# Transformer block with four token mixers and a gated convolutional FFN

A Trainium2 kernel in Tile, and a series of changes to it. Each change is traced through the code, then its result is given.

The kernel runs S = 2048 tokens in NB = 4 blocks of TB = 512. Projections, three recurrent mixers (`group_gdn`, `group_hg`, `group_gla`) and a softmax attention (`fox`) are generators, and `weave` always steps the stream with the lowest `at`, so yield sizes and paces fix the order in which instructions are traced. Intermediate results pass through DRAM scratch such as `p_scr`, `lv_scr`, `x2_scr` and `a_scr`, and a load waits only for stores traced before it. The projections' matrix products use high and low F32R parts summed in PSUM. For blocks 2 and 3 of the up projection, and for the down projection, seven-product block schemes (`pair_up`, `phase_down`) keep shared operands in SBUF tiles whose slots are reused by tag.

## The inputs

The reference program's inputs, by name, type and shape:

~~~text
x: float32 [1, 2048, 1024]
norm1_g: float32 [1, 1024]
w_in: float32 [1, 1024, 3612]
fox_qn_g: float32 [1, 64]
fox_kn_g: float32 [1, 64]
fox_b_f: float32 [1, 4]
fox_on_g: float32 [1, 64]
gdn_conv_w: float32 [1, 4, 768]
gdn_a_log: float32 [1, 4]
gdn_dt_bias: float32 [1, 4]
gdn_on_g: float32 [1, 64]
hg_lb: float32 [1, 256]
hg_on_g: float32 [1, 64]
gla_w_gk: float32 [1, 16, 128]
gla_b_gk: float32 [1, 128]
gla_on_g: float32 [1, 64]
w_out: float32 [1, 1024, 1024]
norm2_g: float32 [1, 1024]
w_up: float32 [1, 1024, 5632]
ffn_conv_w: float32 [1, 3, 5632]
ffn_conv_b: float32 [1, 5632]
w_down: float32 [1, 2816, 1024]
~~~

## The kernel

This version passes the check below. Parts that the changes do not touch are left out, as marked.

~~~python
from contextlib import ExitStack, nullcontext
from itertools import islice
import numpy as np
import concourse.bass as bass
import concourse.tile as tile
from concourse import mybir
from concourse._compat import with_exitstack
F32 = mybir.dt.float32
F32R = mybir.dt.float32r
U8 = mybir.dt.uint8
AF = mybir.ActivationFunctionType
ALU = mybir.AluOpType
AX = mybir.AxisListType
PSUM = bass.MemoryType.PSUM
DRAM = bass.MemoryType.DRAM
S = 2048
D = 1024
KT = D // 128
DFF = 2816
NF = DFF // 128
NB = 4
TB = 512
EPS = 1e-6
BIG = 2.0 ** 60
NEG = -1e30
AHEAD = 20000
N_DENSE, UP_CUT = 26, 16
AT_GDN, AT_HG, AT_GLA = (8, 0.84), (15, 1.11), (15, 1.13)
PACE_FOX = 0.6e-3
V_STEPS, OUT_DELAY = 1, 4
PACE_FOX2 = 1.4
FOX_A = 9
FM_SMALL, FM_FQ, FM_FK, FM_GQ, FM_GK, FM_GV, FM_GZ = 0, 1, 3, 5, 7, 9, 11
FM_HQ, FM_HF, FM_HG, FM_LQ, FM_LK, FM_LG = 13, 15, 17, 19, 20, 21
N_FM = 23
P_G, P_HF, P_HQ, P_LQ, P_LK, P_GATE, N_P = 0, 6, 8, 10, 11, 12, 18
TM_FV, TM_HI, TM_LV = 0, 1, 2
C_G1, C_G2, C_CONV, C_QN, C_KN, C_FON, C_GON, C_HON, C_LON = 0, 8, 16, 40, 41, 42, 43, 44, 45
C_LB, C_LBIAS, C_SBIAS, C_ALOG, C_SIGN = 46, 48, 49, 50, 51
N_COLS = 52
K_BLK2, K_STRICT, K_INCL, K_M16, K_M32, K_SCAN, K_DIAG = 0, 128, 192, 256, 320, 384, 896
N_CST = 1024
LV = (1, 2, 4, 8, 16)
def f32(ap):
    return ap.bitcast(F32)
class Stream:
    def __init__(self, runs, at, period, pace):
        self.runs, self.at, self.period, self.pace, self.start = runs, at, period, pace, at
    def step(self):
        size = next(self.runs[0], self)
        if size is not self:
            self.at += self.pace * (size or 1)
            return
        self.runs = self.runs[1:]
        self.start += self.period
        self.at = max(self.at, self.start)
def weave(streams, leads=None):
    while any(s.runs for s in leads or streams):
        min((s for s in streams if s.runs), key=lambda s: s.at).step()
class Kernel:
    def __init__(self, ctx, tc, ins, out):
        self.ctx, self.tc, self.nc, self.i, self.out = ctx, tc, tc.nc, ins, out
        self.h2, self.cols_tok, self.acc = [None] * NB, [None] * NB, [None] * NB
        self.fox_done, self.fox_early, self.fox_late, self.big = 0, ExitStack(), ExitStack(), None
    def pool(self, ctx, name, bufs, **k):
        return ctx.enter_context(self.tc.tile_pool(name=name, bufs=bufs, **k))
    def w4(self, *shape, dt=F32):
        return self.p4.tile([128, *shape], dt, name="w4")
    def w2(self, *shape, dt=F32):
        return self.p2.tile([128, *(shape or (TB,))], dt, name="w2")
    def wl(self, *shape):
        return self.pl.tile([128, *shape], F32, name="wl")
    def wx(self, *shape):
        return self.px.tile([128, *shape], F32, name="wx")
    def wt(self, *shape):
        return self.pt.tile([128, *(shape or (TB,))], F32, name="wt")
    def wg(self, *shape):
        return self.pg.tile([128, *(shape or (TB,))], F32, name="wg")
# ... lines 79 to 102 left out
    def constants(self):
        nc, pool = self.nc, self.const
        self.eps = pool.tile([128, 1], F32, name="eps")
        nc.vector.memset(self.eps, EPS)
        self.ident = pool.tile([128, 128], F32, name="ident")
        nc.sync.dma_start(out=self.ident, in_=self.i["ident"])
        self.ones = pool.tile([128, 128], F32, name="ones")
        nc.vector.memset(self.ones, 1.0)
        self.cols = pool.tile([128, N_COLS], F32, name="cols")
# ... lines 112 to 114 left out
    def head_norm(self, small, o, on, n, sq):
        nc = self.nc
        nc.scalar.activation(out=sq, in_=o, func=AF.Square)
        ss = small.tile([128, n * 4], F32, name="nss")
# ... lines 119 to 123 left out
    def phase_mix(self):
# ... lines 125 to 127 left out
        with mixers as ctx:
# ... lines 129 to 140 left out
            cst = self.cst_p.tile([128, N_CST], F32, name="cst")
            nc.sync.dma_start(out=cst, in_=self.i["cst"])
            self.cst = cst
            self.lvmask = self.cst_p.tile([128, 5, 128], U8, name="lvmask")
# ... lines 145 to 147 left out
            self.wgk = self.cst_p.tile([16, 128], F32, name="wgk")
            nc.sync.dma_start(out=self.wgk, in_=self.i["wgk"])
            self.mix_state()
            with dense as ctx:
# ... lines 152 to 155 left out
                self.ps_mm = right("ps_mm", 3, space=PSUM)
                mix = [Stream([f(b) for b in range(NB)], at, N_DENSE, pace) for f, at, pace in (
                    (self.group_gdn, *AT_GDN), (self.group_hg, *AT_HG), (self.group_gla, *AT_GLA))]
                proj = Stream([self.in_proj(b) for b in range(NB)], 0, 0, 1)
                weave([*mix, proj], [proj])
            self.fox_pools()
            weave([*mix, self.fox_stream], mix)
    def k(self, c, n):
        return self.cst[:, c:c + n]
# ... lines 165 to 169 left out
    def mix_state(self):
        nc, p = self.nc, self.cst_p
        self.nega = p.tile([128, 1], F32, name="nega")
        nc.scalar.activation(out=self.nega, in_=self.col(C_ALOG), func=AF.Exp)
        self.sbias = p.tile([128, 1], F32, name="sbias")
        nc.vector.tensor_tensor(out=self.sbias, in0=self.col(C_SBIAS), in1=self.col(C_SIGN), op=ALU.mult)
        lb = p.tile([128, 2], F32, name="lb")
        e = p.tile([128, 2], F32, name="lb_e")
        nc.vector.tensor_tensor(out=e, in0=self.cols[:, C_LB:C_LB + 2], in1=self.cols[:, C_LB:C_LB + 2], op=ALU.subtract)
        nc.scalar.activation(out=e, in_=e, func=AF.Exp)
        r = p.tile([128, 2], F32, name="lb_r")
# ... lines 181 to 183 left out
        self.lb_1m = p.tile([128, 2], F32, name="lb_1m")
        nc.vector.tensor_scalar(out=self.lb_1m, in0=lb, scalar1=-1.0, scalar2=1.0, op0=ALU.mult, op1=ALU.add)
        self.lb_l1m = p.tile([128, 2], F32, name="lb_l1m")
        nc.vector.tensor_scalar(out=self.lb_l1m, in0=self.lb_1m, scalar1=2.0 ** -63, scalar2=None, op0=ALU.max)
        nc.scalar.activation(out=self.lb_l1m, in_=self.lb_l1m, func=AF.Ln)
        self.lb_ln = p.tile([128, 2], F32, name="lb_ln")
        nc.vector.tensor_scalar(out=self.lb_ln, in0=lb, scalar1=2.0 ** -63, scalar2=None, op0=ALU.max)
        nc.scalar.activation(out=self.lb_ln, in_=self.lb_ln, func=AF.Ln)
        z = p.tile([128, 2], F32, name="lb_z")
        nc.vector.tensor_scalar(out=z, in0=lb, scalar1=0.0, scalar2=-1e38, op0=ALU.is_le, op1=ALU.mult)
        nc.vector.tensor_tensor(out=self.lb_ln, in0=self.lb_ln, in1=z, op=ALU.add)
        self.gS = p.tile([128, 2, 128], F32, name="gS")
        self.hS = p.tile([128, 2, 128], F32, name="hS")
        self.lS = p.tile([128, 1, 256], F32, name="lS")
        self.AT = [p.tile([128, 3 - nt, 4, 128], F32, name=f"AT{nt}") for nt in (1, 2)]
        for t in (self.gS, self.hS, self.lS, *self.AT):
            nc.gpsimd.memset(t, 0.0)
        self.carry = p.tile([128, 1], F32, name="carry")
        nc.vector.memset(self.carry, 0.0)
    def block_stats(self, b):
        nc = self.nc
        s2 = self.sm.tile([128, 4, 2], F32, name="xs2")
        for tt in range(4):
            rows = slice(b * TB + tt * 128, b * TB + (tt + 1) * 128)
            for n in range(2):
                with self.first():
                    xt = self.wp.tile([128, TB], F32, name="w_raw", bufs=2)
# ... lines 211 to 213 left out
        ss = self.sm.tile([128, 4], F32, name="xss")
        nc.vector.tensor_reduce(out=ss, in_=s2, axis=AX.X, op=ALU.add)
        self.rsqrt(ss, ss, 1.0 / D)
        ps = self.ps.tile([128, TB], F32, name="ps")
# ... lines 218 to 220 left out
        self.rr = self.hp.tile([128, TB], F32, name="rr")
        nc.scalar.copy(out=self.rr, in_=ps)
        yield
    def first_block(self):
        nc = self.nc
        ps = self.ps.tile([128, TB], F32, name="ps")
# ... lines 227 to 239 left out
        self.rr = self.hp.tile([128, TB], F32, name="rr")
        self.rsqrt(self.rr, ps, 1.0 / D)
        return xs
    def block_h(self, b, xs=None):
# ... lines 244 to 246 left out
        for k in range(KT):
# ... lines 248 to 253 left out
            hi = self.hp.tile([128, TB], F32R, name=f"h_hi{k}")
            lo = self.hp.tile([128, TB], F32R, name=f"h_lo{k}")
# ... lines 256 to 263 left out
    def first(self):
        return self.tc.high_priority(offset=AHEAD)
    def load_half(self, src):
        with self.first():
            raw = self.wp.tile([128, TB], F32, name="w_raw", bufs=2)
            self.nc.sync.dma_start(out=raw, in_=src)
            hi = self.wp.tile([128, TB], F32R, name="w_hi")
            lo = self.wp.tile([128, TB], F32R, name="w_lo")
# ... lines 272 to 276 left out
    def proj_fm(self, t):
        w = self.load_w(self.i["w_fm"][t])
        ps = self.ps_mm.tile([128, TB], F32, name="ps_mm")
        for k in range(KT):
            self.mm3(ps, *w(k, 128), self.h_hi[k], self.h_lo[k], k == 0, k == KT - 1)
            if k % 2 and k < KT - 1:
                yield 0.25
        return ps
    def proj_tm(self, t, consume):
        mm = self.nc.tensor.matmul
        ps = [self.ps_mm.tile([128, 2, 256], F32, name="ps_mm") for _ in range(2)]
        for kk in range(4):
            hi, lo = self.load_half(self.i["w_tm"][t, kk])
            for tt in range(4):
                o = ps[tt // 2][:, tt % 2]
                ts = slice(tt * 128, (tt + 1) * 128)
                for k in (2 * kk, 2 * kk + 1):
                    s = slice(k % 2 * 256, k % 2 * 256 + 256)
                    mm(o, self.h_hi[k][:, ts], hi[:, s], start=(k == 0 and tt % 2 == 0), stop=False,
                       skip_group_check=True)
                    mm(o, self.h_hi[k][:, ts], lo[:, s], start=False, stop=False, skip_group_check=True)
                    mm(o, self.h_lo[k][:, ts], hi[:, s], start=False, stop=(k == KT - 1), skip_group_check=True)
                if tt % 2 and 2 * kk + tt // 2 < 6:
                    yield 0.125
        for tt in range(4):
            consume(tt, ps[tt // 2][:, tt % 2])
    def in_proj(self, b):
        nc = self.nc
        bs = slice(b * TB, (b + 1) * TB)
        with self.first():
            self.block_h(b, self.first_block() if b == 0 else None)
            for _ in self.small_gates(b):
                pass
        stats = self.block_stats(b + 1) if b < NB - 1 else iter(())
        def put(t, slot, scale=None, gate=None):
            next(stats, None)
            ps = yield from self.proj_fm(t)
            with self.first():
                o = self.w2()
                if gate is not None:
                    tmp = self.w2()
                    self.silu(o, ps, tmp, gate)
                elif scale is not None:
                    nc.scalar.activation(out=o, in_=ps, func=AF.Copy, scale=scale)
                else:
                    nc.scalar.copy(out=o, in_=ps)
                nc.sync.dma_start(out=self.p_scr[slot, :, bs], in_=o)
        def put_v(t, w):
            def consume(tt, ps):
                with self.first():
                    o = self.w2(256)
                    nc.scalar.copy(out=o, in_=ps)
                    nc.sync.dma_start(out=self.lv_scr[w, b, :, tt], in_=o)
            yield from self.proj_tm(t, consume)
        yield
        for j in range(6):
            yield from put(FM_GQ + j, P_G + j)
            yield 0.25
        for j in range(2):
            yield from put(FM_HF + j, P_HF + j)
            yield 0.25
        for j in range(2):
            yield from put(FM_HQ + j, P_HQ + j, gate=0.125)
            yield 0.25
        yield from put_v(TM_HI, 0)
        yield 0.25
        yield from put(FM_LQ, P_LQ, scale=32.0 ** -0.5)
        yield 0.25
        yield from put(FM_LK, P_LK)
        yield 0.25
        yield from put_v(TM_LV, 1)
        yield 0.25
        fox = self.group_fox(b)
        for n, (t, c) in enumerate(((FM_GZ, C_GON), (FM_HG, C_HON), (FM_LG, C_LON))):
            for j in range(2):
                if n + j:
                    for size in fox:
                        yield size or 0.25
                        if not size:
                            break
                yield from put(t + j, P_GATE + 2 * n + j, gate=self.col(c))
                yield 0.25
        assert next(fox, self) is self
    def small_gates(self, b):
        nc = self.nc
# ... lines 362 to 371 left out
        G = z
# ... lines 373 to 378 left out
        cols = self.cols_tok[b] = self.sm.tile([128, 2, 4, 4], F32, name="cols_tok")
        for w, (t, r) in enumerate(((G, 96), (ls, 64))):
            ps = self.ps.tile([128, TB], F32, name="ps")
# ... lines 382 to 388 left out
    def group_gdn(self, b):
# ... lines 390 to 393 left out
        for part in range(3):
            y = self.w4(2, TB)
            for t in range(2):
                j = part * 2 + t
                w = lambda i: self.col(C_CONV + j * 4 + i)
                raw = gd.tile([128, TB + 3], F32, name="g_raw", bufs=2)
# ... lines 400 to 428 left out
        for part in range(2):
# ... lines 430 to 432 left out
            for t in range(2):
                ps = self.ps.tile([128, TB], F32, name="ps")
# ... lines 435 to 446 left out
        al = self.sm.tile([128, 2, 8], F32, name="g_al")
# ... lines 448 to 459 left out
        glast = self.sm.tile([128, 16], F32, name="glast")
# ... lines 461 to 472 left out
        for i in (0, 2):
            for hh in range(2):
                r = slice(hh * 64, hh * 64 + 64)
                ps = self.ps.tile([128, 2, 2, 128], F32, name="ps")
# ... lines 477 to 485 left out
        N, A = flat(Rb), Rg
        kout = self.w4(4, 256)
        vb = self.w4(4, 256)
        for i in range(4):
            ps = self.ps.tile([128, 2, 256], F32, name="ps")
# ... lines 491 to 499 left out
        D16 = gd.tile([128, 16, 16], F32, name="D16")
# ... lines 501 to 506 left out
        X16 = gd.tile([128, 16, 16], F32, name="X16")
        nc.gpsimd.memset(X16, 0.0)
        nc.gpsimd.memset(X16.rearrange("p a b -> p (a b)")[:, 0:256:17], 1.0)
        tmp = gd.tile([128, 256], F32, name="x16t")
# ... lines 511 to 518 left out
        Y16 = gd.tile([128, 16, 16], F32, name="Y16")
# ... lines 520 to 531 left out
        X, Y, Z = X16f, Y16f, self.w4(16, 64)
        def prod(lhs, rhs):
            ps = [self.ps.tile([128, 8, 64], F32, name="ps") for _ in range(2)]
# ... lines 535 to 552 left out
        Z = self.w4(16, 32)
        ps = self.ps.tile([128, 16, 32], F32, name="ps")
# ... lines 555 to 562 left out
        ps = self.ps.tile([128, 16, 32], F32, name="ps")
# ... lines 564 to 572 left out
        for c in range(8):
# ... lines 574 to 576 left out
            psA = self.ps.tile([128, TB], F32, name="ps")
# ... lines 578 to 580 left out
            R = self.ch.tile([128, 256], F32, name="g_R")
            nc.vector.tensor_tensor(out=R[p], in0=vb[p, i], in1=psA[p, 0:256], op=ALU.subtract)
            yield 0.34
            psV = self.ps.tile([128, TB], F32, name="ps")
# ... lines 585 to 587 left out
            vn = self.ch.tile([128, 256], F32, name="g_vn")
            nc.scalar.copy(out=vn[p], in_=psV[p, 0:256])
            yield 0.33
            psS = self.ps.tile([128, TB], F32, name="ps")
# ... lines 592 to 606 left out
    def lin_attn(self, b, nt, q, k, G, v, S_bd, o_tile):
# ... lines 608 to 615 left out
        def operands(s0):
            Xs = {}
            Gp, kp, qp = (t[:, :, s0:s0 + span] for t in (G, k, q))
            for h in (64, 32, 16, 8, 4, 2, 1):
                X = self.wx(nt, span)
# ... lines 621 to 635 left out
            al = self.sm.tile([128, nt, n], F32, name="al")
# ... lines 637 to 640 left out
        yield
        for c in range(4):
# ... lines 643 to 645 left out
            def rows(h):
                return slice((h % per) * dk, (h % per) * dk + dk)
            def at(t, h, cc, lo, n):
                o0 = cc * 128 - s0 + lo
                return t[rows(h), h // per, o0:o0 + n]
            if nt == 2 or c % 2 == 0:
                ATg = self.AT[nt - 1]
                ATs = [ATg[:, u] for u in range(3 - nt)]
                for g in range(per):
                    p = self.ps2.tile([128, TB], F32, name="ps2")
                    for u in range(2):
                        h, cc = (2 * u + g, c) if nt == 2 else (g, c + u)
                        for l, hl in enumerate((0, 1, 2, 4, 8, 16)):
                            for blk in range(4):
                                mm(p[blk * 32:blk * 32 + 32, l * 64 + u * 32:l * 64 + u * 32 + 32],
                                   at(kp if hl == 0 else Xs[hl], h, cc, blk * 32, 32),
                                   at(qp if hl == 0 else Xs[hl], h, cc, blk * 32, 32), start=True, stop=True)
                        for bk in (0, 64):
                            mm(p[bk:bk + 32, 384 + u * 32:416 + u * 32], at(Xs[32], h, cc, bk, 32),
                               at(Xs[32], h, cc, bk + 32, 32), start=True, stop=True)
                        for bk in (0, 32):
                            mm(p[u * 64 + bk:u * 64 + bk + 32, 448:512], at(Xs[64], h, cc, bk, 32),
                               at(Xs[64], h, cc, 64, 64), start=True, stop=True)
                    acc = self.ch.tile([128, 64], F32, name="l_acc")
                    nc.vector.tensor_tensor(out=acc, in0=p[:, 0:64], in1=self.k(K_DIAG, 64), op=ALU.mult)
# ... lines 671 to 674 left out
                    AT = ATs[0].rearrange("p (u g) t -> p u g t", g=2)[:, :, g] if nt == 2 else None
# ... lines 676 to 690 left out
            AT = ATs[c % len(ATs)]
            po = self.psl.tile([128, TB], F32, name="psl")
# ... lines 693 to 701 left out
            pt = self.psl.tile([128, TB], F32, name="psl")
            for t in range(nt):
                nc.tensor.transpose(pt[:, t * 128:t * 128 + 128], ko[:, t, cl:cl + 128], self.ident)
            kT = self.ch.tile([128, 256], F32, name="l_kT")
            nc.scalar.copy(out=kT[:, :nt * 128], in_=pt[:, :nt * 128])
            yield 0.3
            pu = self.psl.tile([128, TB], F32, name="psl")
# ... lines 709 to 718 left out
    def finish(self, b, o, base, sq, swapped):
# ... lines 720 to 723 left out
        for a in range(2):
            gate = new()
            nc.sync.dma_start(out=gate, in_=self.p_scr[P_GATE + base + a, :, b * TB:(b + 1) * TB])
            ps = (self.ps if swapped else self.psl).tile([128, TB], F32, name="ps" if swapped else "psl")
# ... lines 728 to 765 left out
    def group_gla(self, b):
# ... lines 767 to 770 left out
        G = self.pt.tile([128, 1, TB], F32, name="gla_G", bufs=1)
        gk, z, e, w, l = (self.wt() for _ in range(5))
        nc.sync.dma_start(out=gk[0:16], in_=self.gk_scr[b])
        ps = self.psl.tile([128, TB], F32, name="psl")
# ... lines 775 to 785 left out
    def group_fox(self, b):
        nc = self.nc
        bs = slice(b * TB, (b + 1) * TB)
        for j in range(4):
            ps = yield from self.proj_fm(FM_FQ + j)
            t, f = self.w2(), self.w2()
            hi, lo = self.w2(dt=F32R), self.w2(dt=F32R)
            sq = f32(lo)
            with self.first():
                nc.scalar.copy(out=t, in_=ps)
                nc.scalar.activation(out=sq, in_=t, func=AF.Square)
            yield
            p2 = self.ps_mm.tile([128, TB], F32, name="ps_mm")
            nc.tensor.matmul(p2, self.k(K_BLK2, 128), sq, start=True, stop=True)
            with self.first():
                self.rsqrt(f, p2, 1.0 / 64)
                nc.vector.scalar_tensor_tensor(out=t, in0=t, scalar=0.125 if j < 2 else 1.0, in1=f, op0=ALU.mult,
                                               op1=ALU.mult)
                g = self.col(C_QN if j < 2 else C_KN)
                nc.scalar.activation(out=hi, in_=t, func=AF.Copy, scale=g)
                nc.vector.scalar_tensor_tensor(out=lo, in0=t, scalar=g, in1=f32(hi), op0=ALU.mult, op1=ALU.subtract)
                nc.sync.dma_start(out=self.qk_scr[0, j, :, bs], in_=f32(hi))
                nc.sync.dma_start(out=self.qk_scr[1, j, :, bs], in_=f32(lo))
        def v_out(tt, ps):
            with self.first():
                t = self.w2(4, 2, 64, dt=F32R)
                pv = ps.rearrange("p (h e) -> p h e", e=64)
                nc.scalar.copy(out=t[:, :, 0], in_=pv)
                nc.vector.tensor_tensor(out=t[:, :, 1], in0=pv, in1=f32(t[:, :, 0]), op=ALU.subtract)
                nc.sync.dma_start(out=self.v_scr[b * 4 + tt], in_=f32(t))
        yield from self.proj_tm(TM_FV, v_out)
        yield
    def fox_pools(self):
        nc = self.nc
        right = lambda *a, **k: self.pool(self.ctx, *a, side="right", **k)
        self.fq = self.pool(self.fox_late, "fq", 2, side="right")
        self.f1 = self.pool(self.fox_late, "f1", 1, side="right")
        self.fsm = self.pool(self.fox_late, "fsm", 2, side="right")
        self.fa = self.pool(self.fox_early, "fa", FOX_A, side="right")
        self.ps_s = self.ps_t = right("ps_s", 2, space=PSUM)
        self.ps_o = right("ps_o", 1, space=PSUM)
        self.ii = self.f1.tile([128, 64], F32, name="ii")
        nc.sync.dma_start(out=self.ii, in_=self.i["ii"])
        mk = self.f1.tile([128, 128], F32, name="mk")
        nc.sync.dma_start(out=mk, in_=self.i["maskneg"])
        self.mkr = self.f1.tile([128, 128], F32R, name="mkr")
        nc.vector.tensor_copy(out=self.mkr, in_=mk)
        self.idr = self.f1.tile([128, 128], F32R, name="idr")
        nc.vector.tensor_copy(out=self.idr, in_=self.ident)
        self.fox_stream = Stream([self.fox()], N_DENSE * NB, 0, PACE_FOX)
    def fox_tile(self, b, dt=F32):
        return self.fa.tile([128, 2 * TB], dt, name="fa") if b < 2 else self.big.tile([128, S], dt, name="big")
    def fox(self):
        late, values, nxt = [], iter(()), None
        def run_late():
            todo, late[:] = late[:], []
            for n, f in todo:
                late.append((n - 1, f)) if n > 1 else f()
        units = [(b, h, qp) for b in range(NB) for h in range(4) for qp in range(2)]
        ready = lambda b: b < 2 or self.big is not None
        for n, (b, h, qp) in enumerate(units):
            a, hh = h // 2, h % 2
            while not ready(b):
                yield TB
            if hh == 0 and qp == 0:
                sums = self.fsm.tile([128, 4, 2], F32, name="sums")
            if qp == 0:
                head = nxt or self.fox_head(b, h)
            P = []
            scores = self.fox_scores(b, qp, hh, head, P, sums)
            for size in scores:
                yield size
                run_late()
                for size in islice(values, V_STEPS):
                    yield size
            nxt = qp and n + 1 < len(units) and ready(units[n + 1][0]) and self.fox_head(*units[n + 1][:2])
            yield from values
            values = self.fox_values(b, a, hh, qp, head[3], P, sums, late)
        run_late()
        yield from values
        while late:
            run_late()
            yield 0
    def fox_head(self, b, h):
        nc = self.nc
        bs = slice(b * TB, (b + 1) * TB)
        N = (b + 1) * TB
# ... lines 873 to 875 left out
        qd = self.fq.tile([128, TB], F32R, name="qd")
        ql = self.fq.tile([128, TB], F32R, name="ql")
# ... lines 878 to 889 left out
    def fox_scores(self, b, qp, hh, head, P, sums):
# ... lines 891 to 893 left out
        for t in range(2):
# ... lines 895 to 897 left out
            mx = self.fsm.tile([128, 4], F32, name="mx")
            nkb = (n + TB - 1) // TB
            for kb in range(nkb):
                w = min(TB, n - kb * TB)
                ps = self.ps_s.tile([128, TB], F32, name="pt")
# ... lines 903 to 912 left out
            neg = self.fsm.tile([128, 1], F32, name="neg")
# ... lines 914 to 917 left out
    def fox_values(self, b, a, hh, qp, vst, P, sums, late):
        nc = self.nc
        mm = nc.tensor.matmul
        if hh == 0 and qp == 0:
            self.fox_o = self.fq.tile([128, 4, 2, 64], F32, name="fo")
        o = self.fox_o
        po = self.ps_o.tile([128, TB], F32, name="po")
        nkt = b * 4 + 2 * qp + 2
        values = None
        for kp in range(nkt // 2):
            k0 = kp * 2
            full = kp < nkt // 2 - 1
            pt = self.ps_t.tile([128, TB], F32, name="pt")
# ... lines 931 to 934 left out
            hi = self.fq.tile([128, TB], F32R, name="p_hi")
            lo = self.fq.tile([128, TB], F32R, name="p_lo")
# ... lines 937 to 949 left out
        o2 = self.fq.tile([128, 256], F32, name="o2", bufs=1)
# ... lines 951 to 959 left out
    def fox_out(self, b, a, o, sums, late):
        nc = self.nc
        sq = self.fq.tile([128, 8, 64], F32, name="fsq", bufs=1)
        og = o.rearrange("p t g e -> p (t g) e")
        nc.scalar.activation(out=sq, in_=og, func=AF.Square)
        ss = self.fsm.tile([128, 8], F32, name="fss")
        nc.vector.tensor_reduce(out=ss, in_=sq, axis=AX.X, op=ALU.add)
        rv = self.fsm.tile([128, 8], F32, name="frv")
# ... lines 968 to 973 left out
        def out():
            pt = self.ps_t.tile([128, TB], F32, name="pt")
            for t in range(4):
                nc.tensor.transpose(pt[:, t * 128:t * 128 + 128], o[:, t], self.ident)
            oT = self.fq.tile([128, 8, 64], F32, name="fsq", bufs=1).rearrange("p t e -> p (t e)")
# ... lines 979 to 1000 left out
    def up_pools(self, ctx):
# ... lines 1002 to 1008 left out
        self.fconv = self.fc.tile([128, 2 * NF, 4], F32, name="fconv")
        nc.sync.dma_start(out=self.fconv, in_=self.i["fconv"])
        self.halo = self.fc.tile([128, 2 * NF, 2], F32, name="halo")
        nc.gpsimd.memset(self.halo, 0.0)
    def dense(self, up):
        def ready(b):
            while self.fox_done < 2 * (b + 1):
                yield TB
        yield from ready(0)
        yield from self.out_proj(0)
        yield from ready(1)
        self.up_pools(up)
        out = self.out_proj(1)
        for _ in range(4):
            yield next(out)
        self.out_norm(0)
        self.ffn_in(0)
        yield from out
        yield from self.ffn_up(0, (0, 1), lambda: (self.out_norm(1), self.ffn_in(1)))
        for j in range(1, UP_CUT):
            yield from self.ffn_up(j, (0, 1))
        yield from ready(2)
        yield from self.out_proj(2)
        yield from ready(3)
        yield from self.ffn_up(UP_CUT, (0, 1), lambda: self.out_norm(2))
        yield from self.out_proj(3)
        yield from self.ffn_up(UP_CUT + 1, (0, 1), lambda: self.out_norm(3))
        self.fox_late.close()
        pair_in = self.pair_in()
        for j in range(UP_CUT + 2, NF):
            yield from self.ffn_up(j, (0, 1))
            next(pair_in, None)
        for _ in pair_in:
            pass
        self.n_w = 0
        acc = lambda: self.fo1.tile([128, TB], F32, name="fo_acc")
        raw = lambda: self.wp.tile([128, TB], F32, name="w_raw", bufs=2)
        w = self.pair_weights(0, lambda: self.fo.tile([128, TB], F32, name="fo"), (acc, acc, raw, raw))
        next(w)
        up.close()
        w = self.pair_pools(up, w)
        for j in range(NF):
            self.pair_up(j, w)
            w = None
            yield 7 * 12 * TB
    def out_tiles(self, b):
        if b == 1:
            hi, lo = ([self.hp.tile([128, TB], F32R, name=f"h2_{w}{k}_{b}") for k in range(KT)] for w in range(2))
            return hi, lo
        hi, lo = ([t[:, k] for t in (self.big.tile([128, 4, TB], F32R, name="big") for _ in range(2)) for k in range(4)]
                  for _ in range(2))
        return hi, lo
    def out_proj(self, b):
        nc = self.nc
        bs = slice(b * TB, (b + 1) * TB)
        order = (2, 3, 4, 5, 6, 7, 0, 1)
        with self.first():
            o_hi, o_lo = self.out_tiles(b)
            for k in order:
                raw = self.fo.tile([128, TB], F32, name="fo")
                nc.sync.dma_start(out=raw, in_=self.o_scr[(k - 2) % KT, :, bs])
                self.split(o_hi[k], o_lo[k], raw)
        acc = self.acc[b] = self.fo1.tile([128, TB], F32, name="fo_acc")
        for d in range(KT):
            w = self.load_w(self.i["w_out"][d])
            ps = self.ps_mm.tile([128, TB], F32, name="ps_mm")
            for n, k in enumerate(order):
                self.mm3(ps, *w(k, 128), o_hi[k], o_lo[k], n == 0, n == KT - 1)
                if n % 2 and n < KT - 1:
                    yield 6 * TB
            x2 = self.fo.tile([128, TB], F32, name="fo")
            nc.sync.dma_start(out=x2, in_=self.i["xT"][d, :, bs])
            nc.vector.tensor_tensor(out=x2, in0=ps, in1=x2, op=ALU.add)
            nc.sync.dma_start(out=self.x2_scr[d, :, bs], in_=x2)
            if d == 0:
                nc.scalar.activation(out=acc, in_=x2, func=AF.Square)
            else:
                sq = self.fo1.tile([128, TB], F32, name="fo_sq", bufs=1)
                nc.scalar.activation(out=sq, in_=x2, func=AF.Square)
                nc.vector.tensor_tensor(out=acc, in0=acc, in1=sq, op=ALU.add)
            yield 6 * TB
    def out_norm(self, b):
        nc = self.nc
        r = self.acc[b]
        ps = self.ps_mm.tile([128, TB], F32, name="ps_mm")
        nc.tensor.matmul(ps, self.ones, r, start=True, stop=True)
        self.rsqrt(r, ps, 1.0 / D)
        nc.sync.dma_start(out=self.r2_scr[b], in_=r[0:1, :])
    def ffn_in(self, b):
        nc = self.nc
        h2 = self.h2[b] = []
        with self.first():
            r2 = self.fi.tile([128, TB], F32, name="r2", bufs=1)
            nc.sync.dma_start(out=r2, in_=self.r2_scr[b, 0].partition_broadcast(128))
            for k in range(KT):
                x2 = self.fi.tile([128, TB], F32, name="x2")
# ... lines 1105 to 1107 left out
                hi = self.hp.tile([128, TB], F32R, name=f"h2_0{k}_{b % 2}")
                lo = self.hp.tile([128, TB], F32R, name=f"h2_1{k}_{b % 2}")
# ... lines 1110 to 1114 left out
    def ffn_up(self, j, blocks, between=None):
        nc = self.nc
        ws = [self.load_w(self.i["w_up"][g * NF + j]) for g in range(2)]
        for b in blocks:
            ys = []
            for g in range(2):
                c = g * NF + j
                ps = self.ps_mm.tile([128, TB], F32, name="ps_mm")
                for k in range(KT):
                    self.mm3(ps, *ws[g](k, 128), *self.h2[b][k], k == 0, k == KT - 1)
                    if k % 2 and (g == 0 or k < KT - 1):
                        yield 6 * TB
                u = self.up.tile([128, TB + 2], F32, name=f"u{g}")
                nc.gpsimd.tensor_copy(out=u[:, 0:2], in_=self.halo[:, c])
                with self.first():
                    nc.scalar.copy(out=u[:, 2:], in_=ps)
                nc.gpsimd.tensor_copy(out=self.halo[:, c], in_=u[:, TB:])
                w = lambda i: self.fconv[:, c, i:i + 1]
                y = self.yp.tile([128, TB], F32, name=f"y{g}")
                with self.last(j):
                    nc.vector.tensor_scalar(out=y, in0=u[:, 0:TB], scalar1=w(0), scalar2=None, op0=ALU.mult)
                    for i in (1, 2):
                        nc.vector.scalar_tensor_tensor(out=y, in0=u[:, i:i + TB], scalar=w(i), in1=y, op0=ALU.mult,
                                                       op1=ALU.add)
                ys.append(y)
            with self.last(j):
                nc.scalar.activation(out=ys[0], in_=ys[0], func=AF.Silu, bias=self.fconv[:, j, 3:4])
                nc.vector.scalar_tensor_tensor(out=ys[1], in0=ys[1], scalar=self.fconv[:, NF + j, 3:4], in1=ys[0],
                                               op0=ALU.add, op1=ALU.mult)
                nc.sync.dma_start(out=self.a_scr[j, :, b * TB:(b + 1) * TB], in_=ys[1])
            if b == blocks[0]:
                if between:
                    between()
            yield 6 * TB
    def pair_in(self):
        nc, tt = self.nc, self.nc.vector.tensor_tensor
        self.pr = ExitStack()
        t_p = self.pool(self.pr, "f_t", 1, side="right")
        self.bt = {n: t_p.tile([128, 4, TB], F32, name=n) for n in ("t3", "b22", "t4")}
        self.B = {n: [self.big.tile([128, 4, TB], F32R, name="big") for _ in range(2)] for n in ("b11", "t1", "t2", "b21")}
        r2 = []
        for b in (2, 3):
            r = self.fi.tile([128, TB], F32, name="x2")
            nc.sync.dma_start(out=r, in_=self.r2_scr[b, 0].partition_broadcast(128))
            r2.append(r)
        for k in range(4):
            t3, b22, t4 = (self.bt[n][:, k] for n in ("t3", "b22", "t4"))
            b11, b12, b21 = (self.fo.tile([128, TB], F32, name="fo") for _ in range(3))
            for h, kk, b in ((b11, k, 0), (b12, k, 1), (b22, k + 4, 1), (b21, k + 4, 0)):
                nc.sync.dma_start(out=h, in_=self.x2_scr[kk, :, (2 + b) * TB:(3 + b) * TB])
                nc.vector.scalar_tensor_tensor(out=h, in0=h, scalar=self.col(C_G2 + kk), in1=r2[b], op0=ALU.mult,
                                               op1=ALU.mult)
            t1, t2 = (self.fo1.tile([128, TB], F32, name="fo_acc") for _ in range(2))
            tt(out=t1, in0=b12, in1=b11, op=ALU.subtract)
            tt(out=t2, in0=b22, in1=t1, op=ALU.subtract)
            tt(out=t3, in0=b22, in1=b12, op=ALU.subtract)
            tt(out=t4, in0=b21, in1=t2, op=ALU.subtract)
            for n, src in (("b11", b11), ("t1", t1), ("t2", t2), ("b21", b21)):
                self.split(*(t[:, k] for t in self.B[n]), src)
            yield
    def pair_pools(self, up, steps):
        b2 = self.pool(up, "f_b2", 1)
        self.w2p = self.pool(up, "f_w2", 5)
        self.w3p = self.pool(up, "f_w3", 5)
        def split(n):
            with self.first():
                self.B[n] = [b2.tile([128, 4, TB], F32R, name=f"{n}_{w}") for w in range(2)]
                for k in range(4):
                    self.split(*(t[:, k] for t in self.B[n]), self.bt[n][:, k])
        split("t3")
        split("b22")
        w = next(steps)
        split("t4")
        self.pr.close()
        self.up = self.pool(up, "f_u", 1)
        self.yp = self.pool(up, "f_y", 1)
        return w
    def pair_weight(self, src):
        own = self.wp if self.n_w % 9 < 4 else self.w2p
        self.n_w += 1
        hi = own.tile([128, TB], F32R, name="w_hi")
        lo = own.tile([128, TB], F32R, name="w_lo")
        self.split(hi, lo, src)
        return hi, lo
    def pair_weights(self, j, raw=None, sums=None):
        tt = self.nc.vector.tensor_tensor
        raw = raw or (lambda: self.w3p.tile([128, TB], F32, name="wr"))
        s1, s2, s3, s4 = sums or [lambda: self.w3p.tile([128, TB], F32, name="ws", bufs=3)] * 4
        w, a = {}, {}
        with self.first():
            for g, n in ((0, 0), (1, 0), (1, 1), (0, 1)):
                a[g, n] = raw()
                self.nc.sync.dma_start(out=a[g, n], in_=self.i["w_up"][g * NF + j][:, n * TB:(n + 1) * TB])
            w["a11"] = self.pair_weight(a[0, 0])
            s1 = s1()
            tt(out=s1, in0=a[1, 0], in1=a[1, 1], op=ALU.add)
            w["s1"] = self.pair_weight(s1)
            s2 = s2()
            tt(out=s2, in0=s1, in1=a[0, 0], op=ALU.subtract)
            w["s2"] = self.pair_weight(s2)
            w["a12"] = self.pair_weight(a[0, 1])
            s3 = s3()
            tt(out=s3, in0=a[0, 0], in1=a[1, 0], op=ALU.subtract)
            if sums:
                s4 = s4()
                tt(out=s4, in0=a[0, 1], in1=s2, op=ALU.subtract)
        yield
        with self.first():
            w["s3"] = self.pair_weight(s3)
            if not sums:
                s4 = s4()
                tt(out=s4, in0=a[0, 1], in1=s2, op=ALU.subtract)
            w["s4"] = self.pair_weight(s4)
            w["a22"] = self.pair_weight(a[1, 1])
        yield w
    def pair_up(self, j, first):
        nc, act, tt = self.nc, self.nc.scalar, self.nc.vector.tensor_tensor
        w = first or list(self.pair_weights(j))[-1]
        x = self.ps_mm.tile([128, TB], F32, name="ps_mm")
        v = self.ps_t.tile([128, TB], F32, name="pt")
        y = self.ps_mm.tile([128, TB], F32, name="ps_mm")
        p1, p5, u2 = (self.up.tile([128, TB], F32, name=n) for n in ("p1", "p5", "u2"))
        u = [self.up.tile([128, 2 * TB + 2], F32, name=f"u{g}") for g in range(2)]
        for g in range(2):
            nc.gpsimd.tensor_copy(out=u[g][:, 0:2], in_=self.halo[:, g * NF + j])
        c = lambda g, b: u[g][:, 2 + b * TB:2 + (b + 1) * TB]
        def product(ps, wn, bn, start):
            for k in range(4):
                s = slice(k * 128, k * 128 + 128)
                self.mm3(ps, *(t[:, s] for t in w[wn]), *(t[:, k] for t in self.B[bn]), start and k == 0, k == 3,
                         skip_group_check=True)
        def take(f, **k):
            with self.first():
                f(**k)
# ... lines 1249 to 1263 left out
        with self.last(j):
            for g in range(2):
                f = lambda i: self.fconv[:, g * NF + j, i:i + 1]
                yt = self.yp.tile([128, 2 * TB], F32, name=f"y{g}")
# ... lines 1268 to 1275 left out
    def phase_down(self):
# ... lines 1277 to 1284 left out
        def kept(n, q):
            if (n, q) not in slots:
                i = len(slots)
                if i < 32:
                    if i % 4 == 0:
                        big.append(self.big.tile([128, 4, TB], F32, name="big"))
                    slots[n, q] = big[i // 4][:, i % 4]
                else:
                    slots[n, q] = self.keep.tile([128, TB], F32, name=f"k_{n}{q}")
            return slots[n, q]
        def load(src, t=None):
            if t is None:
                t = (self.fo if n_raw[0] % 8 < 4 else self.ring).tile([128, TB], F32, name="fo")
                n_raw[0] += 1
            nc.sync.dma_start(out=t, in_=src)
            return t
        def parts(src):
            own = self.wp if n_ring[0] % 8 < 4 else self.ring
            n_ring[0] += 1
            hi, lo = own.tile([128, TB], F32R, name="w_hi"), own.tile([128, TB], F32R, name="w_lo")
            self.split(hi, lo, src)
            return hi, lo
        def group(g):
            return [p.tile([128, TB], F32, name=n) for p, n in banks[g * 4:g * 4 + 4]]
        for pair in range(2):
            cs = [slice((2 * pair + c) * TB, (2 * pair + c + 1) * TB) for c in range(2)]
            W = lambda r, k, q: self.i["w_down"][r, k * Q + q]
            a = lambda k, c, q: self.a_scr[k * Q + q, :, cs[c]]
            def p1(q):
                x = kept("a11", q) if pair else load(W(0, 0, q), kept("a11", q))
                return x, load(a(0, 0, q), kept("t", q))
            def p5(q):
                s, t = kept("s", q), kept("t", q)
                x, y = load(W(1, 0, q)), load(W(1, 1, q))
                tt(out=s, in0=x, in1=y, op=add)
                tt(out=t, in0=load(a(0, 1, q)), in1=t, op=sub)
                return s, t
            def p6(q):
                s, t = kept("s", q), kept("t", q)
                y = load(a(1, 1, q), kept("b22", q))
                tt(out=s, in0=s, in1=kept("a11", q), op=sub)
                tt(out=t, in0=y, in1=t, op=sub)
                return s, t
            def p3(q):
                x = kept("a12", q) if pair else load(W(0, 1, q), kept("a12", q))
                s = (self.fo if n_raw[0] % 8 < 4 else self.ring).tile([128, TB], F32, name="fo")
                n_raw[0] += 1
                tt(out=s, in0=x, in1=kept("s", q), op=sub)
                return s, kept("b22", q)
            def p7(q):
                x, y = load(W(1, 0, q)), load(a(0, 1, q))
                tt(out=x, in0=kept("a11", q), in1=x, op=sub)
                tt(out=y, in0=kept("b22", q), in1=y, op=sub)
                return x, y
            def p2(q):
                return kept("a12", q), load(a(1, 0, q))
            def p4(q):
                x, y = load(W(1, 1, q)), load(a(1, 0, q))
                tt(out=y, in0=y, in1=kept("t", q), op=sub)
                return x, y
            def product(f, ps, start, tail=0, done=None):
                ops = []
                for q in range(Q):
                    with self.first():
                        x, y = f(q)
                        ops.append((parts(x), parts(y)))
                    if q < Q - tail:
                        for d in R4:
                            one(ps[d], ops[q], d, q, start)
                for d in R4:
                    for q in range(Q - tail, Q):
                        one(ps[d], ops[q], d, q, start)
                    if done:
                        done(d)
# ... lines 1359 to 1362 left out
            def take(n, ps, r, c):
                res = []
                for d in R4:
                    t = self.dn.tile([128, TB], F32, name=f"{n}_{d}")
                    with self.first():
                        act.copy(out=t, in_=ps[d])
                    res.append(t)
                for d in R4:
                    x2 = self.dn.tile([128, TB], F32, name="x2o", bufs=3)
                    nc.sync.dma_start(out=x2, in_=self.x2_scr[r * 4 + d, :, cs[c]])
                    tt(out=res[d], in0=res[d], in1=x2, op=add)
                return res
            def give(d, ps, t, r, c):
                with self.first():
                    tt(out=t, in0=ps[d], in1=t, op=add)
                nc.sync.dma_start(out=self.out[r * 4 + d, :, cs[c]], in_=t)
            g = pair
            x, v = group(g), group(1 - g)
            product(p1, x, True)
            r1 = take("p1", x, 0, 0)
            product(p5, v, True)
            r5 = take("p5", v, 1, 1)
            product(p6, x, False)
            r2 = take("u2", x, 0, 1)
            product(p3, v, False)
            for d in R4:
                give(d, v, r2[d], 0, 1)
            product(p7, x, False)
            for d in R4:
                give(d, x, r5[d], 1, 1)
            y = group(1 - g)
            product(p2, y, True)
            for d in R4:
                give(d, y, r1[d], 0, 0)
            r4 = []
            for d in R4:
                x2 = self.dn.tile([128, TB], F32, name=f"u2_{d}")
                nc.sync.dma_start(out=x2, in_=self.x2_scr[4 + d, :, cs[0]])
                r4.append(x2)
            product(p4, x, False, 3 if pair else 0, lambda d: give(d, x, r4[d], 1, 0))
    def run(self):
        tc, ctx = self.tc, self.ctx
        dram = ctx.enter_context(tc.tile_pool(name="scr", bufs=1, space=DRAM))
        self.const = ctx.enter_context(tc.tile_pool(name="const", bufs=1))
        self.c_scr = dram.tile([NB, 4, TB], F32, name="c_scr")
        self.g_scr = dram.tile([NB, 2, 4, TB], F32, name="g_scr")
        self.d_scr = dram.tile([NB, 8, 16, 16, 16], F32, name="d_scr")
        self.i_scr = dram.tile([NB, 2, 8, 16, 16, 16], F32, name="i_scr")
        self.p_scr = dram.tile([N_P, 128, S], F32, name="p_scr")
        self.lv_scr = dram.tile([2, NB, 128, 4, 256], F32, name="lv_scr")
        self.gk_scr = dram.tile([NB, 16, TB], F32, name="gk_scr")
        self.o_scr = dram.tile([8, 128, S], F32, name="o_scr")
        self.qk_scr = dram.tile([2, 4, 128, S], F32, name="qk_scr")
        self.v_scr = dram.tile([16, 128, 4, 2, 64], F32, name="v_scr")
        self.x2_scr = dram.tile([8, 128, S], F32, name="x2_scr")
        self.r2_scr = dram.tile([NB, 1, TB], F32, name="r2_scr")
        self.a_scr = dram.tile([NF, 128, S], F32, name="a_scr")
# ... lines 1420 to 1444 left out
def _layout(i):
# ... lines 1446 to 1464 left out
    for c, n in ((C_QN, "fox_qn_g"), (C_KN, "fox_kn_g"), (C_FON, "fox_on_g"), (C_GON, "gdn_on_g"),
                 (C_HON, "hg_on_g"), (C_LON, "gla_on_g")):
        cols[:, c] = np.tile(g(n)[0], 2)
# ... lines 1468 to 1483 left out
def kernel(**inputs):
# ... lines 1485 to 1488 left out
    ins = {n: nc.dram_tensor(n, v.shape, mybir.dt.from_np(v.dtype), kind="ExternalInput").ap()
           for n, v in arrays.items()}
    out = nc.dram_tensor("yT", (KT, 128, S), F32, kind="ExternalOutput").ap()
# ... lines 1492 to 1496 left out
~~~

## The check

Each version is built for the chip and then run in the instruction-level simulator with its race detector on. The run must end, and the outputs must be finite and agree with the reference within bounds. A version can fail by a data race (a PSUM bank conflict among them), a semaphore race, a deadlock, NaN or inf, wrong values, a read of memory that it has not written, or a refusal by the build. The simulator fills memory that was never written with NaN and refuses most reads of bytes that still belong to an earlier tile. Tile gives a tile its slot at its first write; tiles of one tag take their slots in the order in which the code first writes them, while other ready work may be reordered; a deadlock over slots is found when the kernel is built.

## Change 1, to the kernel above

~~~diff
--- before.py
+++ after.py
@@ -1188,7 +1188,6 @@
         self.pr.close()
         self.up = self.pool(up, "f_u", 1)
         self.yp = self.pool(up, "f_y", 1)
-        return w
     def pair_weight(self, src):
         own = self.wp if self.n_w % 9 < 4 else self.w2p
         self.n_w += 1
@@ -1198,8 +1197,8 @@
         return hi, lo
     def pair_weights(self, j, raw=None, sums=None):
         tt = self.nc.vector.tensor_tensor
-        raw = raw or (lambda: self.w3p.tile([128, TB], F32, name="wr"))
-        s1, s2, s3, s4 = sums or [lambda: self.w3p.tile([128, TB], F32, name="ws", bufs=3)] * 4
+        raw = raw or (lambda: self.w2p.tile([128, TB], F32, name="wr"))
+        s1, s2, s3, s4 = sums or [lambda: self.w2p.tile([128, TB], F32, name="ws", bufs=3)] * 4
         w, a = {}, {}
         with self.first():
             for g, n in ((0, 0), (1, 0), (1, 1), (0, 1)):
~~~

The change drops `return w` from `pair_pools`, so `pair_up` for `j = 0` receives `None`, and it moves the default `wr` and `ws` tiles from `w3p` to `w2p`. Two things are to be checked: whether `pair_up` for `j = 0` still obtains all seven weight pairs, and whether the `w_hi` and `w_lo` slots of the set built through `pair_pools` are released for the sets that follow.

`pair_pools` still runs `w = next(steps)`, so the first set for `j = 0` is finished and then dropped, and `dense` calls `pair_up(0, None)`. There `first or list(self.pair_weights(j))[-1]` runs the generator to its end, where `yield w` hands over `a11`, `s1`, `s2`, `a12`, `s3`, `s4` and `a22`, built from the same four `w_up` pieces. All seven pairs are present.

The dropped set has `n_w` 0 to 6: four pairs in `wp`, three in `w2p`. Only `self.split` touches them, so each slot frees when its split ends. The new set, 7 to 13, takes two more of the 5 `w2p` slots, then four in `wp` and one in `w2p` on freed slots. Each later set's splits are traced after the preceding `pair_up`, so no wait points forward.

In `w2p`, `wr` needs 4 of its 5 slots. `ws` has 3, and `s4` is written after the last reader of `s1`. Both pools have 5 bufs, so these 8 tiles of 2 KiB per partition only change pool.

Verdict: it passes the check.

Result: the version passed the check.

## Change 2, to the kernel above

This one passes the check and is taken as given; some later changes start from it.

~~~diff
--- before.py
+++ after.py
@@ -25,7 +25,7 @@
 NEG = -1e30
 AHEAD = 20000
 N_DENSE, UP_CUT = 26, 16
-AT_GDN, AT_HG, AT_GLA = (8, 0.84), (15, 1.11), (15, 1.13)
+AT_GDN, AT_HG, AT_GLA = (8, 0.84), (14.4, 1.11), (15, 1.13)
 PACE_FOX = 0.6e-3
 V_STEPS, OUT_DELAY = 1, 4
 PACE_FOX2 = 1.4
@@ -638,7 +638,7 @@
             nc.vector.tensor_tensor(out=qi, in0=qi, in1=qp, op=ALU.mult)
             return s0, Xs, kp, qp, ko, qi, al
         ahead = operands(0)
-        yield
+        yield 1.6
         for c in range(4):
             if c * 128 % span == 0:
                 s0, Xs, kp, qp, ko, qi, al = ahead
~~~

## Change 3, to the kernel above

~~~diff
--- before.py
+++ after.py
@@ -1030,12 +1030,15 @@
         yield from ready(2)
         yield from self.out_proj(2)
         yield from ready(3)
-        yield from self.ffn_up(UP_CUT, (0, 1), lambda: self.out_norm(2))
-        yield from self.out_proj(3)
-        yield from self.ffn_up(UP_CUT + 1, (0, 1), lambda: self.out_norm(3))
+        out = self.out_proj(3)
+        for _ in range(4):
+            yield next(out)
+        self.out_norm(2)
+        yield from out
+        yield from self.ffn_up(UP_CUT, (0, 1), lambda: self.out_norm(3))
         self.fox_late.close()
         pair_in = self.pair_in()
-        for j in range(UP_CUT + 2, NF):
+        for j in range(UP_CUT + 1, NF):
             yield from self.ffn_up(j, (0, 1))
             next(pair_in, None)
         for _ in pair_in:
~~~

The change runs `out_proj(3)` before `ffn_up(UP_CUT)`, calls `out_norm(2)` after four of its steps, and moves `fox_late.close()` and `pair_in` one `ffn_up` earlier. Two things are to be checked: whether `acc[2]` keeps its `fo_acc` slot until `out_norm(2)` although `acc[3]` is written first, and whether every access to `fq`, `f1` and `fsm` tiles is issued before `fox_late.close()`.

Up to `pair_in`, `fo_acc` tiles are first written in the order `acc[0]` to `acc[3]`, then `t1`, `t2`. The tag has at least two slots, since the first write of `t2` in `pair_in` reads `t1`. In `out_proj`, d = 0 yields three times among its products and once after `acc`, so four `next(out)` include the first write of `acc[3]`. A slot is free for it: `out_norm(1)`, the last user of `acc[1]`, was traced in `ffn_up(0, ...)`. `acc[2]` keeps its own until `out_norm(2)`, the next call. `out_norm(3)` runs inside `ffn_up(16)`, ahead of the `r2_scr` loads in `pair_in`, which first steps after `ffn_up(17)`.

`ready(3)` waits for a `fox_done` of 8, two per block, and still precedes `out_proj(3)`. In `fox` the last unit's values drain in the final `yield from values`, so the `out` they queue runs in `while late:`, behind all score and value steps. After it, nothing on `fq`, `f1` or `fsm` is left to issue. `fox_late.close()` follows all of `out_proj(3)` and `ffn_up(16)`.

Verdict: it passes the check.

Result: the version passed the check.

## Change 4, on top of change 2

~~~diff
--- before.py
+++ after.py
@@ -1317,20 +1317,23 @@
                 s, t = kept("s", q), kept("t", q)
                 x, y = load(W(1, 0, q)), load(W(1, 1, q))
                 tt(out=s, in0=x, in1=y, op=add)
-                tt(out=t, in0=load(a(0, 1, q)), in1=t, op=sub)
+                x, y = load(a(0, 1, q)), load(a(0, 0, q))
+                tt(out=t, in0=x, in1=y, op=sub)
                 return s, t
-            def p6(q):
-                s, t = kept("s", q), kept("t", q)
-                y = load(a(1, 1, q), kept("b22", q))
-                tt(out=s, in0=s, in1=kept("a11", q), op=sub)
-                tt(out=t, in0=y, in1=t, op=sub)
-                return s, t
+            def p1(q):
+                x = kept("a11", q) if pair else load(W(0, 0, q), kept("a11", q))
+                tt(out=kept("s", q), in0=kept("s", q), in1=x, op=sub)
+                return x, load(a(0, 0, q))
             def p3(q):
                 x = kept("a12", q) if pair else load(W(0, 1, q), kept("a12", q))
+                y = load(a(1, 1, q), kept("b22", q))
                 s = (self.fo if n_raw[0] % 8 < 4 else self.ring).tile([128, TB], F32, name="fo")
                 n_raw[0] += 1
                 tt(out=s, in0=x, in1=kept("s", q), op=sub)
-                return s, kept("b22", q)
+                tt(out=kept("t", q), in0=y, in1=kept("t", q), op=sub)
+                return s, y
+            def p6(q):
+                return kept("s", q), kept("t", q)
             def p7(q):
                 x, y = load(W(1, 0, q)), load(a(0, 1, q))
                 tt(out=x, in0=kept("a11", q), in1=x, op=sub)
~~~

The change rewrites the operand functions of `phase_down`, so that `p1` subtracts `a11` from `s`, `p3` loads `b22` and updates `t`, and `p6` only returns `s` and `t`. Two things are to be checked: whether `kept("s", q)` holds the sum from `p5` when `p1` subtracts from it, and whether `kept("s", q)` and `kept("t", q)` hold their final values when `p6` returns them.

The old `def p1` stays above `p5`, and the new one below rebinds the name. The calls keep their order: `product(p1, x, True)`, then `p5`, `p6`, `p3`. For pair 0 and q = 0, `p1` loads into `kept("a11", 0)`, which is `big[0][:, 0]`, and this first write gives the tile its slot. Then `tt(out=kept("s", q), in0=kept("s", q), in1=x, op=sub)` reads `big[0][:, 1]`. The sum comes from `p5`, whose product is later, so those bytes still belong to an earlier tile of the `big` tag, last filled by `self.B` in `pair_in`. The simulator refuses the read.

`p5` then overwrites `s` with the bare sum, which wipes out the subtraction, and `p3`, which turns `t` into `b22` minus `t`, comes after `p6`. So `p6` would return neither final value. This second fault is met later because `p1` is the first product. On a chip the stale `s` would simply be overwritten by `p5`, but the unfinished operands of `p6` would give wrong sums.

Verdict: it reads memory that it has not written, or goes out of bounds.

Result: the version read memory that it had not written, or went out of bounds.

~~~text
RuntimeError: Attempt to read data for sbuf tensor big_28445 (id: 3944) accessed memory that's potentially conflicting with
  - big_24343 (line 1154, id: 3211)
~~~

## Change 5, on top of change 2

~~~diff
--- before.py
+++ after.py
@@ -25,7 +25,7 @@
 NEG = -1e30
 AHEAD = 20000
 N_DENSE, UP_CUT = 26, 16
-AT_GDN, AT_HG, AT_GLA = (8, 0.84), (14.4, 1.11), (15, 1.13)
+AT_GDN, AT_HG, AT_GLA = (8, 0.84), (14.4, 1.11), (14.4, 1.13)
 PACE_FOX = 0.6e-3
 V_STEPS, OUT_DELAY = 1, 4
 PACE_FOX2 = 1.4
~~~

The change starts the `group_gla` stream at 14.4 instead of 15, the same start as `group_hg`. Two things are to be checked: whether `put_v(TM_LV, 1)` issues its stores to `lv_scr[1, b]` before `group_gla` issues the load of that block, and whether the `wx` slots suffice when the `operands` tiles of `group_hg` and `group_gla` are written in the new order.

In block 0, `in_proj` spends 1 on its opening `yield`, 10 on the G, HF and HQ `put`s, 1 on `put_v(TM_HI, 0)` and 2 on `P_LQ` and `P_LK`, so `put_v(TM_LV, 1)` begins at 14. `proj_tm` yields 0.125 six times before it calls `consume`, so the stores to `lv_scr[1, 0]` are issued in the step that opens at 14.75. After its step at 14.375 `proj` stands at 14.5, and `weave` turns to the two streams at 14.4. `v` is an argument of `lin_attn`, so `group_gla` loads it, in a line left out, ahead of `operands(0)`, and no printed line of `group_gla` yields before that; the load falls in that step, while `proj` is still three steps from its stores. A load waits only for stores traced before it. Nothing has written this slab, so all 128 × 4 × 256 values arrive as NaN.

Each `operands` call takes nine `wx` tiles. `group_gla` yields once before its first `operands` call and `group_hg` twice, so the two calls fall in the steps that open at 15.53 and 16.62, with that of `group_gla` first. A deadlock over slots there would stop the build and would not leave `lv_scr` unwritten.

Verdict: it produces NaN or inf.

Result: the version produced NaN or inf.

~~~text
NonfiniteError: lv_scr_65 has 131072 nan elements, 100%
~~~

## Change 6, on top of change 3

~~~diff
--- before.py
+++ after.py
@@ -1379,21 +1379,20 @@
                 with self.first():
                     tt(out=t, in0=ps[d], in1=t, op=add)
                 nc.sync.dma_start(out=self.out[r * 4 + d, :, cs[c]], in_=t)
-            g = pair
-            x, v = group(g), group(1 - g)
+            v, x = group(0), group(1)
+            product(p5, v, True)
+            r5 = take("p5", v, 1, 1)
             product(p1, x, True)
             r1 = take("p1", x, 0, 0)
-            product(p5, v, True)
-            r5 = take("p5", v, 1, 1)
+            product(p3, v, False)
             product(p6, x, False)
             r2 = take("u2", x, 0, 1)
-            product(p3, v, False)
             for d in R4:
                 give(d, v, r2[d], 0, 1)
             product(p7, x, False)
             for d in R4:
                 give(d, x, r5[d], 1, 1)
-            y = group(1 - g)
+            y = group(0)
             product(p2, y, True)
             for d in R4:
                 give(d, y, r1[d], 0, 0)
~~~

The change reorders the products of `phase_down` to run `p5` before `p1` and `p3` before `p6`, and fixes the PSUM groups for both pairs. Two things are to be checked: whether `kept("t", q)` holds this pair's `a(0, 0, q)` when `p5` subtracts it, and whether `kept("b22", q)` and `kept("s", q)` hold the values `p3` needs when it reads them.

`kept` hands out slots in order of first request, and `product(p5, v, True)` is now the first product. For pair 0 and q = 0, `kept("s", 0)` is `big[0][:, 0]` and `kept("t", 0)` is `big[0][:, 1]`. `p5` writes `s`, which gives the tile its slot. Then `tt(out=t, in0=load(a(0, 1, q)), in1=t, op=sub)` reads `t`, but `a(0, 0, q)` is loaded into it only by `p1`, whose product follows. Those bytes still belong to an earlier tile of the `big` tag, last filled by `self.B` in `pair_in`, and the simulator refuses the read.

`p3` also runs too early. Both `load(a(1, 1, q), kept("b22", q))` and the subtraction of `a11` from `s` stand in `p6`, so `p3` would return an unloaded `b22` and `a12` minus the bare sum. This second fault is met later because `p5` comes first.

A chip would be harmed as well: `p5` would multiply a stale `t`, and `p1` would then replace the difference by `a(0, 0, q)` before `p6` uses it.

Verdict: it reads memory that it has not written, or goes out of bounds.

Result: the version read memory that it had not written, or went out of bounds.

~~~text
RuntimeError: Attempt to read data for sbuf tensor big_28445 (id: 3944) accessed memory that's potentially conflicting with
  - big_24181 (line 1157, id: 3191)
~~~
